# A change to a kernel

A Trainium2 kernel in raw Bass. Each change is traced through the code before it is run; then its result is given, and at the end why.

## The inputs

From the reference program:

~~~python
D_MODEL = 1024
BATCH = 1
SEQ = 256
DEPTH = 1
N_MEM = 256
D_MIX = D_MODEL
D_MLSTM = D_MIX // 2
N_MLSTM_HEADS = 4
MLSTM_HEAD_DIM = D_MLSTM // N_MLSTM_HEADS
MLSTM_CHUNK = 128
CONV_WIDTH = 5
D_GMLP = D_MIX - D_MLSTM
N_GMLP_GROUPS = 4
GMLP_GROUP_DIM = D_GMLP // N_GMLP_GROUPS
GMLP_CHUNK = 128
N_GATES = 4 * N_MLSTM_HEADS
PROJ_COLS = 4 * D_MLSTM + N_GATES + 2 * D_GMLP
N_XATTN_HEADS = 4
XATTN_HEAD_DIM = D_MODEL // N_XATTN_HEADS
N_EXPERT_GROUPS = 4
EXPERTS_PER_GROUP = 8
N_EXPERTS = N_EXPERT_GROUPS * EXPERTS_PER_GROUP
TOP_K_IN_GROUP = 2
D_EXPERT = D_MODEL // 2
MOE_BLOCK = 128
RMS_EPS = 1e-6
LN_EPS = 1e-5
NEG_INIT = -1e30
DEPTH_2 = 2
N_BRANCHES = 3
NORM_EPS = 1e-6
D_HYENA = 512
HYENA_EMB_DIM = 33
HYENA_FILTER_ORDER = 64
HYENA_FAST_DECAY_PCT = 0.3
HYENA_SLOW_DECAY_PCT = 1.5
HYENA_DECAY_TARGET = 1e-2
GLA_HEADS = 4
GLA_KEY_DIM = 512
GLA_VALUE_DIM = 512
GLA_HEAD_K = GLA_KEY_DIM // GLA_HEADS
GLA_HEAD_V = GLA_VALUE_DIM // GLA_HEADS
GLA_CHUNK = 64
def setup_inputs(seed=0):
    out = dict(first_inputs(seed))
    for name, value in second_inputs(seed + 1).items():
        if name != "x":
            out[name + "_2"] = value
    return out
def setup_inputs(seed=0):
    import zlib
    import numpy as np
    out = dict(_drawn_inputs(seed))
    spreads = {}
    factors = {'conv_b': 4.993, 'b_rg': 8.0, 'ln_v_b': 5.698}
    for name, (base, spread) in spreads.items():
        noise = np.random.default_rng([zlib.crc32(name.encode()), seed]).standard_normal(out[name].shape)
        drawn = base * np.exp(spread * noise) if base else spread * noise
        out[name] = jnp.asarray(drawn.astype(out[name].dtype))
    for name, factor in factors.items():
        out[name] = (out[name] * factor).astype(out[name].dtype)
    return out
~~~

## The kernel

This version passes the check below. Parts that the changes do not touch are left out, as marked.

~~~python
import concourse.bass as bass
from concourse import mybir
import contextlib
import numpy as np
F32 = mybir.dt.float32
F32R = mybir.dt.float32r
BF16 = mybir.dt.bfloat16
I32 = mybir.dt.int32
ALU = mybir.AluOpType
ACT = mybir.ActivationFunctionType
AX = mybir.AxisListType
T = 256
# ... lines 13 to 17 left out
GROUPS = 16
UNITS_PER_GROUP = 12
U_B2 = U_MOE + GROUPS * UNITS_PER_GROUP
# ... lines 21 to 40 left out
CON = {}
_n = 0
for _name, _w in [("ident", 128), ("ones", 128), ("le", 128), ("ge", 128), ("lt", 128),
                  ("mf", 128), ("mb", 128), ("onehot", 512), ("iota", 64), ("cf", 130), ("cb", 130),
                  ("m1", 128), ("m2", 64), ("edge", 64), ("lrone", 1)]:
    CON[_name] = _n
    _n += _w
N_CON = _n
def constants():
# ... lines 50 to 52 left out
    def put(name, a):
        c[:a.shape[0], CON[name]:CON[name] + a.shape[1]] = a
    put("ident", (s == t).astype(np.float32))
    put("ones", np.ones((128, 128), np.float32))
    put("le", (s <= t).astype(np.float32))
# ... lines 58 to 65 left out
    put("iota", np.broadcast_to(np.arange(64, dtype=np.float32)[None], (128, 64)))
    le = (s <= t).astype(np.float32)
    cf = np.concatenate([le - le[:, 63:64], le[:, 63:64], 1.0 - le[:, 63:64]], axis=1)
# ... lines 69 to 73 left out
    for a in (0, 64):
        m1[a:a + 64, a:a + 64] = le[:64, :64]
# ... lines 76 to 107 left out
class Signal:
    def __init__(self, nc, name, step=1):
        self.sem, self.step, self.n, self.at, self.known = nc.alloc_semaphore(name), step, 0, {}, False
    def up(self, *event):
        self.n += self.step
        if event:
            assert self.at.setdefault(event, self.n) == self.n, (self.sem.name, event)
        return self.sem, self.step
# ... lines 116 to 119 left out
    def now(self):
        return self.sem, self.n
class Port:
    def __init__(self, engine=None):
        self.engine, self.met, self.chunk = engine, {}, 0
    def wait_ge(self, sem, value):
        if self.met.get(sem.name, 0) < value:
            self.met[sem.name] = value
            if self.engine:
                self.engine.wait_ge(sem, value)
    def then_inc(self, sem, step):
        return self
    def matmul(self, *a, **k):
        return self.engine.matmul(*a, **k) if self.engine else self
    def transpose(self, *a):
        return self.engine.transpose(*a) if self.engine else self
    def activation(self, *a, **k):
        return self.engine.activation(*a, **k) if self.engine else self
# ... lines 138 to 141 left out
    def tensor_scalar(self, *a):
        return self.engine.tensor_scalar(*a) if self.engine else self
    def scalar_tensor_tensor(self, *a):
        return self.engine.scalar_tensor_tensor(*a) if self.engine else self
    def tensor_copy(self, *a):
        return self.engine.tensor_copy(*a) if self.engine else self
# ... lines 148 to 173 left out
BASE = 16896
# ... lines 175 to 185 left out
CON_WIDTH = {"iota": 64, "onehot": 512, "cf": 130, "cb": 130, "m2": 64, "edge": 64, "lrone": 1}
# ... lines 187 to 196 left out
def homes():
# ... lines 198 to 206 left out
    assert u == U_B2 + R
# ... lines 208 to 210 left out
class Region:
    def __init__(self, nc, start, end):
        self.nc, self.o, self.end = nc, start, end
    def __call__(self, name, shape, dt=F32, keep=True):
# ... lines 215 to 220 left out
        assert self.o <= self.end, (name, self.o, self.end)
        return t
class Memory:
    def __init__(self, nc):
        def at(name, shape, off, dt=F32):
            return nc.alloc_sbuf_tensor_at(name, shape, dt, offset=off)
        fix = Region(nc, BASE, 229344)
        self.X = fix("X", [128, 2, 1024])
        HA_AT = fix.o
        self.HA = fix("HA", [128, 8, 256], F32R)
        LA_AT = fix.o
        self.LA = fix("LA", [128, 8, 256], F32R)
        HB_AT = fix.o
        self.HB = fix("HB", [128, 8, 256], F32R)
        LB_AT = fix.o
        self.LB = fix("LB", [128, 8, 256], F32R)
# ... lines 237 to 242 stand in the diff
        self.JNK = fix("JNK", [128, 2, 512], BF16)
        self.DIAG = fix("DIAG", [128, 2, 128])
        self.RING = fix("RING", [128, R, 2048], keep=False)
        self.RINGL = fix("RINGL", [128, R, 2048], F32R)
        Z, ZEND = fix.o, fix.end
        self.P = [nc.alloc_psum_tensor(f"P{i}", [128, 512], F32) for i in range(8)]
        z = Region(nc, Z, ZEND)
# ... lines 250 to 275 left out
        self.DN = z("DN", [128, 4])
        self.QX = at("QX", [128, 4, 256], Z + 16384)
        self.PX = at("PX", [128, 2, 2, 256], Z + 28672)
        self.PTX = at("PTX", [128, 2, 256], Z + 32768)
        K1_AT = ZEND - 8192
        WF_AT = Z + 34816
        WR_AT = WF_AT + 16384
        assert WR_AT + 8192 <= K1_AT - 8192
# ... lines 284 to 298 stand in the diff
        self.HF = z("HF", [128, 2, 2, 512])
        self.HBI = z("HBI", [1, 512])
        self.XTMP = z("XTMP", [128, 512])
        self.W3 = z("W3", [64, 1024])
        assert z.o == WR_AT
        self.ZP = z("ZP", [33, 256])
        self.W1 = z("W1", [33, 64])
# ... lines 306 to 330 left out
        assert WF_AT + 4096 + 16384 <= K1_AT - 8192
# ... lines 332 to 382 left out
        assert SM_AT + 8192 <= K1_AT
# ... lines 384 to 402 left out
        self.free = {b: [] for b in range(8)}
        self.bank = {}
        self.held = set()
        self.turn, self.misc = 0, 0
    def con(self, name, a=0, b=None, p=128):
        c = CON[name]
# ... lines 409 to 417 left out
    def next_bank(self, event, hold=False):
        while self.turn % 4 in self.held:
            self.turn += 1
        b = self.turn % 4
        self.turn += 1
        if hold:
            self.held.add(b)
        self.bank[event] = b
# ... lines 426 to 430 left out
    def begin(self):
        self.free = {b: [] for b in range(8)}
        self.held = set()
        self.turn, self.misc = 0, 0
def plain(ap):
    return ap.bitcast(F32)
# ... lines 437 to 441 left out
class Signals:
    def __init__(self, nc):
        self.every = []
        def signal(name, step=1):
# ... lines 446 to 450 left out
        self.turn = signal("turn")
        self.product = signal("product")
        self.gathered = signal("gathered")
        self.combined = signal("combined")
        self.gen_p = signal("gen_p")
        self.hi = signal("hi")
        self.square = signal("square")
# ... lines 458 to 460 left out
        self.evac = signal("evac")
# ... lines 462 to 468 left out
        self.scale = signal("scale")
        self.norm_lo = signal("norm_lo")
        self.act_lo = signal("act_lo")
        self.drain = signal("drain")
# ... lines 473 to 499 left out
def hi_half(e, m, s, c):
# ... lines 501 to 503 left out
    elif c >= B2:
# ... lines 505 to 510 left out
def lo_half(e, m, s, c):
    e.wait_ge(*s.hi[c])
    e.tensor_tensor(m.lo(c), m.raw(c), plain(m.hi(c)), ALU.subtract).then_inc(*s.lo_of(c).up(c))
# ... lines 514 to 517 left out
def square(e, m, s, x, column, scale, *event, width=512):
    n = s.square.n
    e.wait_ge(s.square.sem, n - 1)
    e.activation(m.JNK[:, n % 2 if n > 1 else 0, 0:width], x, ACT.Square, bias=0.0, scale=scale,
                 accum_out=column).then_inc(*s.square.up(*event))
def mean_square(e, m, s, tag, t, n):
    square(e, m, s, m.X[:, t, n * 512:(n + 1) * 512], m.SM[:, 200 + 2 * t + n:201 + 2 * t + n], (1.0 / D) ** 0.5, tag, t, n)
# ... lines 525 to 537 left out
    e.activation(y, y, ACT.Exp, scale=-0.5).then_inc(*s.root.up(tag, t))
# ... lines 539 to 544 left out
    e.scalar_tensor_tensor(a, y, mean, y, ALU.mult, ALU.mult).then_inc(*s.rstd.up("step", tag, t))
# ... lines 546 to 552 left out
def rstd_diagonal(e, m, s, tag, t, before=None):
# ... lines 554 to 569 left out
        m.free[b] = [(s.norm_lo, (tag, t, 4 * i + 3))]
# ... lines 571 to 576 left out
def norm_lo(e, m, s, tag, hi, lo, gain, t, i):
    ta = slice(t * 128, (t + 1) * 128)
    e.wait_ge(*s.norm_hi[tag, t, 4 * i + 3])
    for q in range(4):
        k = 4 * i + q
        e.scalar_tensor_tensor(lo[:, k, ta], m.P[4 + 2 * t + i][:, q * 128:(q + 1) * 128], m.par(gain, k),
                               plain(hi[:, k, ta]), ALU.mult, ALU.subtract).then_inc(*s.norm_lo.up(tag, t, k))
# ... lines 584 to 606 left out
    m.free[b] = [freed]
# ... lines 608 to 659 left out
        m.free[b] = [freed(1)]
def stream_tile(e, m, s, c0, j, t, a, freed, pairs=(0, 1, 2, 3)):
# ... lines 662 to 667 left out
    elif j == 3:
        p.then_inc(*s.stream.up("t0", c0 + j))
    if j == 3:
        m.free[b] = [freed]
# ... lines 672 to 711 left out
        e.tensor_tensor(v, v, m.LNG[:, :], ALU.mult).then_inc(*s.gained.up("mult", t))
# ... lines 713 to 715 left out
def tensor_mixer(e, m, s):
# ... lines 717 to 751 left out
    p.then_inc(*s.turn.up("columns"))
    m.free[7] = [(s.drain, ("columns",))]
# ... lines 754 to 783 left out
    y = Operand(m.HA, m.LA, lambda k, t: (s.act_hi, ("y", k)), lambda k, t: (s.act_lo, ("y", k)))
# ... lines 785 to 795 left out
def tensor_scores(e, m, s, h):
# ... lines 797 to 806 left out
    m.free[4] = [(s.drain, ("weights", h))]
# ... lines 808 to 814 left out
    m.free[5] = [(s.drain, ("exponents", h))]
def tensor_numerators(e, m, s, h):
# ... lines 817 to 825 left out
    m.free[b] = [(s.evac, ("caug", h))]
    e.wait_ge(*s.drain["weights", h])
# ... lines 828 to 833 left out
    m.free[6] = [(s.drain, ("outs", h))]
# ... lines 835 to 838 left out
    m.free[7] = [(s.drain, ("inters", h))]
# ... lines 840 to 845 left out
def tensor_heads(e, m, s, p_):
# ... lines 847 to 854 left out
    p.then_inc(*s.turn.up("heads", p_))
    m.free[b] = [(s.act_lo, ("y", 2 * p_ + 1))]
# ... lines 857 to 869 left out
    m.free[b] = [(s.drain, ("gmlp", 2 * half + 1))]
def scalar_mixer(e, m, s):
# ... lines 872 to 899 left out
    for t, landed in enumerate((s.mem0_in, s.mem1_in)):
        for n in range(2):
            e.wait_ge(*landed[0])
            square(e, m, s, m.MEM[:, t, n * 512:(n + 1) * 512], m.SM[:, 200 + 2 * t + n:201 + 2 * t + n],
# ... lines 904 to 928 left out
    e.activation(rt, rt, ACT.Exp, scale=-1.0).then_inc(*s.func.up("exp f"))
# ... lines 930 to 945 left out
    e.activation(rt, rt, ACT.Exp, scale=-1.0).then_inc(*s.func.up("row scales"))
# ... lines 947 to 1031 left out
    bank = m.P[m.bank[QK_CHUNK[i]]]
# ... lines 1033 to 1055 left out
    e.activation(y, y, ACT.Exp, scale=-0.5).then_inc(*s.func.up("root", *tag))
def scalar_weights(e, m, s, h):
    e.wait_ge(*s.drain["exponents", h])
    e.activation(m.MN[:, h % 2, :], m.MN[:, h % 2, :], ACT.Exp).then_inc(*s.func.up("weights", h))
# ... lines 1060 to 1075 left out
def scalar_head_square(e, m, s, h):
    e.wait_ge(*s.drain["out", h])
    for t in range(2):
        square(e, m, s, m.HS[:, t, h * 128:(h + 1) * 128], m.SM[:, 4 + h * 2 + t:5 + h * 2 + t], 1.0, "head", h, t, width=128)
def scalar_heads(e, m, s, p):
    e.wait_ge(*s.turn["heads", p])
# ... lines 1082 to 1090 left out
def vector_mixer(e, m, s):
# ... lines 1092 to 1096 left out
    e.wait_ge(*s.square["mix", 0, 0])
# ... lines 1098 to 1108 left out
    e.wait_ge(*s.square["mix", 1, 0])
# ... lines 1110 to 1120 left out
    for t in range(2):
        e.wait_ge(*s.square["mem", t, 1])
# ... lines 1123 to 1140 left out
    e.scalar_tensor_tensor(m.FG[:, :, :], m.FG[:, :, :], 0.0, m.RT1[:, :, :], ALU.min, ALU.subtract).then_inc(*s.vec.up("lf"))
# ... lines 1142 to 1152 left out
    e.tensor_tensor(m.IG[:, :, :], m.IG[:, :, :], m.RT1[:, :, :], ALU.subtract).then_inc(*s.vec.up("u"))
# ... lines 1154 to 1174 left out
    e.wait_ge(*s.turn["columns"])
# ... lines 1176 to 1191 left out
    for t in range(2):
        e.wait_ge(*s.vec["rstd", "ln"])
        e.tensor_scalar(m.GV[:, t, :], m.GV[:, t, :], m.SM[:, 24 + 2 * t:25 + 2 * t], m.SM[:, 2 + t:3 + t],
                        ALU.subtract, ALU.mult).then_inc(*s.vec.up("centred", t))
# ... lines 1196 to 1226 left out
def vector_square(e, m, s, t):
    e.tensor_tensor_reduce(m.JNK[:, 1, :], m.X[:, t, 512:1024], m.X[:, t, 512:1024], 1.0 / D, 0.0, ALU.mult, ALU.add,
                           m.SM[:, 201 + 2 * t:202 + 2 * t]).then_inc(*s.square_v.up(t))
def vector_norm_root(e, m, s, tag, t, before):
    e.wait_ge(*s.square[tag, t, 1])
# ... lines 1232 to 1234 left out
def vector_conv(e, m, s, i):
    out = m.QK[:, i, :]
    e.wait_ge(*s.evac["qk", i])
    for j in (0, 1, 3, 4):
        if j:
            e.wait_ge(*s.conv.now)
# ... lines 1241 to 1252 left out
def vector_weights(e, m, s, h):
# ... lines 1254 to 1270 left out
    e.wait_ge(*s.func["weights", h])
# ... lines 1272 to 1274 left out
    p.then_inc(*s.drain.up("weights", h))
# ... lines 1276 to 1294 left out
def vector_head_norm(e, m, s, p):
    ss = m.SM[:, 4 + 4 * p:8 + 4 * p]
    e.wait_ge(*s.square["head", 2 * p + 1, 1])
# ... lines 1298 to 1307 left out
def vector_heads(e, m, s, p):
    e.wait_ge(*s.act_hi["y", 2 * p + 1])
    for q in (2 * p, 2 * p + 1):
        e.scalar_tensor_tensor(m.LA[:, q, :], m.P[m.bank["heads", p]][:, (q % 2) * 256:(q % 2) * 256 + 256],
                               m.par("g_head", q), plain(m.HA[:, q, :]), ALU.mult, ALU.subtract).then_inc(*s.act_lo.up("y", q))
def vector_gated(e, m, s, half):
# ... lines 1314 to 1318 left out
    for g in (2 * half, 2 * half + 1):
        e.wait_ge(*s.act_hi["y", 4 + g])
        e.tensor_tensor(m.LA[:, 4 + g, :], m.GU[:, g, :], plain(m.HA[:, 4 + g, :]),
                        ALU.subtract).then_inc(*s.act_lo.up("y", 4 + g))
# ... lines 1323 to 1326 left out
def sync_attend(e, m, s, A):
# ... lines 1328 to 1347 left out
    e.wait_ge(*s.act_lo["att", 7])
# ... lines 1349 to 1360 left out
def tensor_attend(e, m, s):
# ... lines 1362 to 1371 left out
    m.free[b] = [(s.drain, ("bias",))]
# ... lines 1373 to 1383 left out
    att = Operand(m.HB, m.LB, lambda k, t: (s.act_hi, ("att", k)), lambda k, t: (s.act_lo, ("att", k)))
    step = lambda j: stream_rows(e, m, s, (57, 58, 59, 60), j, att, lambda t: (s.drain, ("attended", t, 0)))
# ... lines 1386 to 1409 left out
    m.free[b] = [(s.evac, ("att exp", h))]
def tensor_att_turn(e, m, s, h):
# ... lines 1412 to 1418 left out
    p.then_inc(*s.turn.up("att", h))
    m.free[6] = [(s.drain, ("att turned", h))]
def tensor_att_out(e, m, s, h):
# ... lines 1422 to 1430 left out
    m.free[7] = [(s.act_lo, ("att", 2 * h + 1))]
# ... lines 1432 to 1475 left out
def scalar_att_exp(e, m, s, h):
    sm = m.SM[:, 160 + 8 * (h % 2):168 + 8 * (h % 2)]
    e.wait_ge(*s.vec["att max", h])
    if h > 1:
        e.wait_ge(*s.turn["att", h - 2])
    for t in range(2):
        p = e.activation(m.PX[:, h % 2, t, :], m.P[4 + h % 2][:, t * 256:(t + 1) * 256], ACT.Exp, bias=sm[:, 2 + t:3 + t],
                         scale=XS, accum_out=sm[:, 4 + t:5 + t])
# ... lines 1484 to 1489 left out
def vector_attend(e, m, s):
# ... lines 1491 to 1510 left out
    e.tensor_tensor(m.WRL[:, :, :], m.WR[:, :, :], plain(m.WRH[:, :, :]), ALU.subtract).then_inc(*s.vec.up("wrl"))
# ... lines 1512 to 1521 left out
    e.wait_ge(*s.square["moe", 0, 1])
# ... lines 1523 to 1545 left out
def vector_att_turn(e, m, s, h):
    e.wait_ge(*s.turn["att", h])
# ... lines 1548 to 1550 left out
def vector_att_out(e, m, s, h):
    e.wait_ge(*s.act_hi["att", 2 * h + 1])
    for k in range(2):
        e.tensor_tensor(m.LB[:, 2 * h + k, :], m.P[7][:, k * 256:(k + 1) * 256], plain(m.HB[:, 2 * h + k, :]),
                        ALU.subtract).then_inc(*s.act_lo.up("att", 2 * h + k))
def tensor_route_lower(e, m, s):
    for t in range(2):
        e.wait_ge(*s.drain["attended", t, 0])
    for i in range(2):
# ... lines 1560 to 1567 left out
        p.then_inc(*s.turn.up("route", i))
        m.free[b] = [(s.act_lo, ("route", 2 * i + 1))]
def tensor_route_upper(e, m, s, t):
    e.wait_ge(*s.drain["attended", t, 1])
    for i in range(2):
# ... lines 1573 to 1578 left out
        p.then_inc(*s.turn.up("route", t, i))
        m.free[b] = [(s.act_lo, ("route", 5 + 2 * i, t))]
def tensor_route(e, m, s):
    b = m.next_bank("logits")
    assert b != 1
# ... lines 1584 to 1587 left out
    for k in range(8):
        if k < 4:
            hi, lo = m.RXH[:, k, :], m.RXL[:, k, :]
            e.wait_ge(*s.act_lo["route", k])
        else:
# ... lines 1593 to 1595 left out
            for t in range(2):
                e.wait_ge(*s.act_lo["route", k, t])
# ... lines 1598 to 1602 left out
    m.free[b] = [(s.evac, ("logits",))]
# ... lines 1604 to 1608 left out
    p.then_inc(*s.turn.up("logits"))
# ... lines 1610 to 1616 left out
    e.matmul(m.P[1][:, 192:224], m.ONB[:, :], m.MB[:, 1, :], start=False, stop=True).then_inc(*s.product.up("places"))
    m.free[1] = [(s.count, ("ready",))]
def scalar_route_lower(e, m, s):
    for i in range(2):
        e.wait_ge(*s.turn["route", i])
# ... lines 1622 to 1627 left out
def scalar_route_upper(e, m, s, t, q):
    k = 4 + q
    e.wait_ge(*s.turn["route", t, 1])
# ... lines 1631 to 1652 left out
def gpsimd_route(e, m, s):
# ... lines 1654 to 1659 left out
    e.tensor_tensor(m.NLO[:, 1, :], m.XN[:, :], plain(m.NHI[:, 1, :]), ALU.subtract).then_inc(*s.gained.up("moe"))
# ... lines 1661 to 1671 left out
def vector_route_lower(e, m, s):
    for i in range(2):
        for q in range(2):
            k = 2 * i + q
            e.wait_ge(*s.act_hi["route", 2 * i + 1])
            e.scalar_tensor_tensor(m.RXL[:, k, :], m.P[4 + i][:, q * 256:(q + 1) * 256], m.par("g_moe", k),
                                   plain(m.RXH[:, k, :]), ALU.mult, ALU.subtract).then_inc(*s.act_lo.up("route", k))
def vector_route_upper(e, m, s, t, q):
    k, ta = 4 + q, slice(t * 128, (t + 1) * 128)
    e.wait_ge(*s.act_hi["route", 5 + q // 2 * 2, t])
    e.scalar_tensor_tensor(m.RUL[:, q, ta], m.P[6 - 2 * t + q // 2][:, (q % 2) * 128:(q % 2) * 128 + 128],
                           m.par("g_moe", k), plain(m.RUH[:, q, ta]), ALU.mult, ALU.subtract).then_inc(*s.act_lo.up("route", k, t))
# ... lines 1684 to 1688 left out
def numbered(e, m, s, rest, tag):
    shape = list(rest.shape)
    io = m.con("iota", 0, shape[2]).unsqueeze(1).broadcast_to(shape)
# ... lines 1692 to 1696 left out
def one_hot(e, m, s, rest, index, hot, tag):
    shape = list(rest.shape)
    io = m.con("iota", 0, shape[2]).unsqueeze(1).broadcast_to(shape)
    e.wait_ge(*s.vec["first", tag])
    e.tensor_tensor(hot, io, spread(index, *shape), ALU.is_equal).then_inc(*s.vec.up("hot", tag))
def vector_route(e, m, s):
    e.wait_ge(*s.square["moe", 1, 1])
# ... lines 1704 to 1709 left out
    e.scalar_tensor_tensor(m.NLO[:, 0, :], m.X[:, 0, :], m.SM[:, 12:13], plain(m.NHI[:, 0, :]), ALU.mult,
                           ALU.subtract).then_inc(*s.norm_lo.up("moe", 0))
    e.wait_ge(*s.turn["logits"])
# ... lines 1713 to 1734 left out
    e.tensor_tensor(tmg, groups, spread(gm, 128, 2, 4), ALU.subtract).then_inc(*s.vec.up("group gaps"))
# ... lines 1736 to 1751 left out
    e.wait_ge(*s.product["places"])
    e.wait_ge(*s.vec["not chosen"])
    e.tensor_tensor(g32(1), m.P[1][:, 128:192].rearrange("p (t c) -> p t c", t=2), g32(1), ALU.add).then_inc(*s.vec.up("places"))
def vector_route_weights(e, m, s):
    max1, max2, ohg, tmg, tm = (route_small(m, 4, 8 * i, 8) for i in range(5))
    pt, qd, w1, w2 = (route_row(m, 3, 2 * i + 2)[:, 2 * i:2 * i + 2] for i in range(4))
    one, two, weights = route_32(m, ONE), route_32(m, TWO), route_32(m, 5)
    e.tensor_tensor(tm, max2, max1, ALU.subtract).then_inc(*s.vec.up("gaps"))
# ... lines 1760 to 1776 left out
    for t in range(2):
        e.tensor_scalar(weights[:, t, :], one[:, t, :], w1[:, t:t + 1], None, ALU.mult).then_inc(*s.vec.up("weight 1", t))
        e.wait_ge(*s.vec["weight 1", t])
        e.scalar_tensor_tensor(weights[:, t, :], two[:, t, :], w2[:, t:t + 1], weights[:, t, :], ALU.mult,
                               ALU.add).then_inc(*s.vec.up("weight", t))
    e.wait_ge(*s.vec["weight", 1])
    e.scalar_tensor_tensor(route_32(m, 2), route_32(m, 1), float(CAP), weights, ALU.is_ge, ALU.mult).then_inc(*s.vec.up("left over"))
# ... lines 1784 to 1788 left out
def sync_experts(e, m, s, A):
    e.wait_ge(*s.product["places"])
    e.wait_ge(*s.vec["places"])
# ... lines 1792 to 1816 left out
def tensor_experts(e, m, s):
    tensor_prepare(e, m, s, 0, 2)
    tensor_prepare(e, m, s, 0, 3)
    for g in range(GROUPS):
        G = g // 2 + 1
        for kp in range(4):
            tensor_products(e, m, s, g, 0, kp)
            if g == 0 and kp < 3:
                tensor_prepare(e, m, s, 0, 4 + kp)
            elif g and G < GROUPS // 2 and kp % 2:
                tensor_prepare(e, m, s, G, (6 if g % 2 else 1) + kp // 2)
            elif kp % 2 == 0:
                tensor_filter(e, m, s, *filter_step(g, kp // 2))
        for kp in range(4):
            tensor_products(e, m, s, g, 1, kp)
            if g == 0:
                tensor_prepare(e, m, s, *((0, 7), (0, 8), (1, 1), (1, 2))[kp])
            elif G < GROUPS // 2 and kp % 2 and not (g % 2 and kp == 3):
                tensor_prepare(e, m, s, G, (8 if g % 2 else 3) + kp // 2)
            elif kp % 2 == 0:
                tensor_filter(e, m, s, *filter_step(g, 2 + kp // 2))
# ... lines 1838 to 1840 left out
        elif g < GROUPS - 1:
# ... lines 1842 to 1848 left out
        p.then_inc(*s.turn.up("hidden", g))
        m.free[b] = [(s.evac, ("hidden", g))]
        if g % 2 == 0 and G < GROUPS // 2:
# ... lines 1852 to 1856 left out
        if g == GROUPS - 2:
            tensor_combine(e, m, s, g)
            tensor_general(e, m, s)
def tensor_prepare(e, m, s, G, step):
    if step in (2, 3, 4, 5):
# ... lines 1862 to 1873 left out
        p.then_inc(*s.gathered.up(G, q))
        m.free[b] = [(s.drain, ("xt", G, q))]
    if step in (7, 8):
        b = m.next_misc(("swt", G, step - 7))
        e.wait_ge(*s.vec["slot weights", G])
        for sig, event in m.free[b]:
            e.wait_ge(*sig[event])
# ... lines 1881 to 1887 stand in the diff
    e.wait_ge(*s.landed[m.home[u]][u])
    e.wait_ge(*s.drain["xt", G, kp])
    for sig, event in m.free[which]:
        e.wait_ge(*sig[event])
    for q in range(2):
        k = 2 * kp + q
        for x in range(2):
            c = (g % 2) * 128 + x * 64
            p = e.matmul(m.P[which][x * 64:(x + 1) * 64, :], m.XT[:, r, k, c:c + 64],
                         w[:, x * 1024 + q * 512:x * 1024 + q * 512 + 512], start=k == 0, stop=k == 7)
    p.then_inc(*s.unit.up(u))
    if kp == 3:
        m.free[which] = [(s.drain, ("hidden", g))] if which else [(s.evac, ("silu", g))]
def tensor_down(e, m, s, g, k):
    u = first_unit(g) + 8 + k
    w = m.slot[m.home[u]]
    e.wait_ge(*s.landed[m.home[u]][u])
    e.wait_ge(*s.evac["hidden", g])
    for n in range(2):
        for sig, event in m.free[2 + n]:
            e.wait_ge(*sig[event])
        for x in range(2):
            p = e.matmul(m.P[2 + n][x * 64:(x + 1) * 64, :], m.HT[:, k, x * 64:(x + 1) * 64],
# ... lines 1911 to 1932 stand in the diff
        b = m.next_misc(("sine", l, i))
        if i == 0:
            e.wait_ge(*s.hw1_in[l])
            e.wait_ge(*s.zpos_in[0])
        else:
            e.wait_ge(*s.hw2_in[l])
            e.wait_ge(*s.func["sine", l, 0])
# ... lines 1940 to 1943 left out
        m.free[b] = [(s.drain, ("sine", l, i))]
# ... lines 1945 to 1953 left out
        m.free[b] = [(s.drain, ("taps", l, t, n))]
# ... lines 1955 to 1968 left out
        m.free[b] = [(s.evac, ("filter", l, kind, h))]
# ... lines 1970 to 1977 left out
        m.free[b] = [(s.drain, ("gain", n))]
def scalar_experts(e, m, s):
# ... lines 1980 to 1982 left out
    for g in range(GROUPS):
        G = g // 2 + 1
# ... lines 1985 to 1987 left out
        if g % 2 and G < GROUPS // 2:
# ... lines 1989 to 1991 left out
        if g % 2 and G < GROUPS // 2:
# ... lines 1993 to 1996 left out
        if g:
            e.wait_ge(*s.turn["hidden", g - 1])
        e.activation(m.GS[:, :], m.P[0][:, :], ACT.Silu).then_inc(*s.evac.up("silu", g))
        e.wait_ge(*s.turn["hidden", g])
        if g:
            e.wait_ge(*s.unit[first_unit(g) - 1])
        e.activation(m.HT[:, :, :], m.P[m.bank["hidden", g]][:, :].rearrange("p (k s) -> p k s", k=4),
                     ACT.Copy).then_inc(*s.evac.up("hidden", g))
        scalar_filter(e, m, s, *filter_step(g, 4))
        scalar_filter(e, m, s, *filter_step(g, 5))
# ... lines 2007 to 2021 stand in the diff
        e.activation(m.FA[:, :], m.FA[:, :], ACT.Sin).then_inc(*s.func.up("sine", l, i - 6))
    if 22 <= i < 26:
        kind, h = (i - 22) // 2, i % 2
        e.wait_ge(*s.product["filter", l, kind, h])
        e.wait_ge(*s.unit[first_unit(7)])
        e.activation((m.K1 if l else m.K0W)[:, kind, h, :], m.P[m.bank["spectrum", l, kind, h]][:, :],
                     ACT.Copy).then_inc(*s.evac.up("filter", l, kind, h))
def gpsimd_experts(e, m, s):
    gpsimd_general(e, m, s)
    e.wait_ge(*s.evac["filter", 0, 1, 1])
    e.wait_ge(*s.combined[GROUPS - 2, 1, 1])
    e.tensor_copy(m.K0[:, :, :, :], m.K0W[:, :, :, :]).then_inc(*s.gained.up("filter"))
def vector_experts(e, m, s):
    vector_prepare(e, m, s, 0, 1)
    most = route_row(m, 6, 1)
    e.tensor_reduce(most, m.P[1][:, 192:224], AX.X, ALU.max).then_inc(*s.count.up("most"))
    e.wait_ge(*s.count["most"])
    e.tensor_copy(m.CNT[:, 0:1], most).then_inc(*s.count.up("ready"))
    for step in (2, 3, 4, 5):
        vector_prepare(e, m, s, 0, step)
# ... lines 2042 to 2047 stand in the diff
        for which in range(2):
# ... lines 2049 to 2056 stand in the diff
        if g == 0:
            vector_prepare(e, m, s, 1, 3)
            vector_prepare(e, m, s, 1, 4)
        elif g < GROUPS - 1:
            vector_combine(e, m, s, g - 1)
        if g % 2 == 0 and G < GROUPS // 2:
            vector_prepare(e, m, s, G, 5)
        vector_filter(e, m, s, *filter_step(g, 4))
        vector_filter(e, m, s, *filter_step(g, 5))
# ... lines 2066 to 2072 stand in the diff
def vector_prepare(e, m, s, G, step):
    pair = slice(4 * G, 4 * G + 4)
    if step == 1:
        e.wait_ge(*s.vec["places"])
        e.wait_ge(*s.gained["moe"])
        if G:
            e.wait_ge(*s.gathered[G - 1, 3])
            e.wait_ge(*s.vec["slot weights", G - 1])
        for t in range(2):
            p = e.tensor_tensor(m.SS[:, t, :].rearrange("p (e c) -> p e c", e=4),
                                m.con("iota").unsqueeze(1).broadcast_to([128, 4, 64]),
                                spread(route_32(m, 1)[:, t, pair], 128, 4, 64), ALU.is_equal)
        p.then_inc(*s.vec.up("slots", G))
    if step in (2, 3, 4, 5):
        q = step - 2
        e.wait_ge(*s.gathered[G, q])
        if G > 1:
            e.wait_ge(*s.unit[first_unit(2 * G - 3) + 7])
        if G % 2:
            e.wait_ge(*s.unit[39])
        e.tensor_tensor(m.XT[:, G % 2, 2 * q:2 * q + 2, :], m.P[m.bank["xt", G, q]][:, :].rearrange("p (k s) -> p k s", k=2),
                        spread(m.PARS[:, PAR["g_moe"] + 2 * q:PAR["g_moe"] + 2 * q + 2], 128, 2, 256),
                        ALU.mult).then_inc(*s.drain.up("xt", G, q))
    if step == 6:
        if G:
            e.wait_ge(*s.turn["swt", G - 1, 1])
        e.wait_ge(*s.vec["weight", 1])
        e.wait_ge(*s.vec["slots", G])
# ... lines 2101 to 2106 stand in the diff
            vector_combine_part(e, m, s, g, t, n)
def vector_combine_part(e, m, s, g, t, n):
    v = m.X[:, t, n * 512:(n + 1) * 512]
    e.wait_ge(*s.combined[g, t, n])
    e.tensor_tensor(v, m.P[m.bank["combined", g, t, n]][:, :], v, ALU.add).then_inc(*s.drain.up("moe", g, t, n))
def vector_filter(e, m, s, l, i):
    if 0 <= i < 7 or 8 <= i < 15:
# ... lines 2114 to 2142 left out
    if i in (20, 21):
# ... lines 2144 to 2151 left out
        e.tensor_tensor(m.HF[:, 1, t, :], m.HF[:, 0, t, :], m.HF[:, 1, t, :], ALU.subtract).then_inc(*s.vec.up("odd", l, t))
# ... lines 2153 to 2159 left out
def sync_general(e, m, s, A):
    e.wait_ge(*s.count["ready"])
    with e.overflow(m.CNT[0:1, 0:1], CAP):
        e.wait_ge(*s.combined[GROUPS - 2, 1, 1])
# ... lines 2164 to 2173 left out
def tensor_general(e, m, s):
    e.wait_ge(*s.count["ready"])
    with e.overflow(m.CNT[0:1, 0:1], CAP):
        e.wait_ge(*s.drain["moe", GROUPS - 2, 1, 1])
# ... lines 2178 to 2227 left out
def vector_general(e, m, s):
    e.wait_ge(*s.count["ready"])
    with e.overflow(m.CNT[0:1, 0:1], CAP):
        e.wait_ge(*s.combined[GROUPS - 2, 1, 1])
        e.wait_ge(*s.evac["filter", 1, 1, 1])
        e.wait_ge(*s.gained["moe"])
        for t in range(2):
            p = e.tensor_tensor(m.XN2[:, t, :], plain(m.NHI[:, t, :]), plain(m.NLO[:, t, :]), ALU.add)
# ... lines 2236 to 2290 left out
def sync_end(e, m, s, A):
# ... lines 2292 to 2296 left out
    e.wait_ge(*s.out.now)
# ... lines 2298 to 2308 left out
        m.free[b] = [(s.norm_lo, ("raw " + tag, t, 4 * i + 3))]
def tensor_between(e, m, s):
    g = GROUPS - 1
# ... lines 2312 to 2316 left out
def tensor_layer(e, m, s, l):
    mix, ffn = f"mix{l}", f"ffn{l}"
# ... lines 2319 to 2321 left out
    for t in range(2):
        for j in range(4):
            if (t, j) == (0, 3 if l else 1):
                if l:
                    raw_turn(e, m, s, "mix1", 1, [(s.resid, (0, 1, 1, n)) for n in range(2)])
                else:
                    raw_turn(e, m, s, "mix0", 1, [(s.drain, ("moe", GROUPS - 1, 1, n)) for n in range(2)])
            stream_tile(e, m, s, chunk("v"), j, t, raw, (s.evac, ("vv", l, t)))
    step = lambda j: stream_rows(e, m, s, range(chunk("g"), chunk("g") + 4), j, raw, lambda t: (s.evac, ("go", l, t)))
# ... lines 2331 to 2361 left out
    gate = lambda which, i: stream_t(e, m, s, chunk(which, 3 * (i // 2) + i % 2), a, (s.evac, ("sigmoid", l, which, i)))
    pool = Operand(m.PH, m.PL, lambda k, t: (s.act_hi, ("pool", l, k)), lambda k, t: (s.act_lo, ("pool", l, k)))
    gla = Operand(m.GH, m.GL, lambda k, t: (s.act_hi, ("gla", l, k)), lambda k, t: (s.act_lo, ("gla", l, k)))
    hy = Operand(m.HH, m.HL, lambda k, t: (s.act_hi, ("hy", l, k)), lambda k, t: (s.act_lo, ("hy", l, k)))
    branch = lambda which, x, p: stream_t(e, m, s, chunk(which, 3 * p + 2), x,
                                          (s.merged if which == "pb" else s.drain, (l, which, p)), kt=4, parts=2)
# ... lines 2368 to 2394 left out
    y = Operand(m.HB, m.LB, lambda k, t: (s.act_hi, ("merged", l, k)), lambda k, t: (s.act_lo, ("merged", l, k)))
# ... lines 2396 to 2416 left out
            stream_tile(e, m, s, chunk("ffn"), j, t, raw, (s.evac, ("bn", l, t)))
# ... lines 2418 to 2427 left out
    for t, j in ((0, 0), (0, 1), (0, 2), (1, 0), (0, 3), (1, 1), (1, 2), (1, 3)):
# ... lines 2429 to 2434 left out
        elif j == 3:
# ... lines 2436 to 2438 left out
def tensor_pool(e, m, s, l):
    for i in range(2):
# ... lines 2441 to 2448 left out
        m.free[6 + i] = [(s.act_lo, ("pool", l, 2 * i + 1))]
# ... lines 2450 to 2458 left out
        m.free[b] = [(s.drain, ("decay", l, t, d))]
# ... lines 2460 to 2469 left out
        m.free[b] = [(s.evac, ("gla k", l, h, d))]
def tensor_gla_scores(e, m, s, l, h):
# ... lines 2472 to 2477 left out
    p.then_inc(*s.turn.up("gla k", l, h))
# ... lines 2479 to 2490 left out
    m.free[4] = [(s.drain, ("gla scores", l, h))]
# ... lines 2492 to 2498 left out
    m.free[5] = [(s.evac, ("gla state", l, h))]
def tensor_gla_out(e, m, s, l, h):
    hc = slice(h * 128, (h + 1) * 128)
    for t in range(2):
        e.wait_ge(*s.vec["gla weights", l, h])
# ... lines 2504 to 2511 left out
def tensor_gla_turn(e, m, s, l):
    e.wait_ge(*s.vec["zv", l, 11])
    for t in range(2):
# ... lines 2515 to 2518 left out
        p.then_inc(*s.turn.up("zv", l, t))
        m.free[4 + t] = [(s.evac, ("zv", l, t))]
    for i in range(2):
# ... lines 2522 to 2528 left out
        p.then_inc(*s.turn.up("gla", l, i))
        m.free[6 + i] = [(s.act_lo, ("gla", l, 2 * i + 1))]
# ... lines 2531 to 2540 left out
        m.free[b] = [(s.drain, ("spectrum", l, h, kind))]
# ... lines 2542 to 2553 left out
def tensor_ffn_turn(e, m, s, l, t):
    e.wait_ge(*s.evac["bn", l, t])
    for i in range(4):
# ... lines 2557 to 2562 left out
        if t and i % 2:
            p.then_inc(*s.turn.up("bt", l, i // 2))
            m.held.discard(b)
            m.free[b] = [(s.evac, ("bt", l, i // 2))]
def tensor_down_tile(e, m, s, l, i, t):
    c, ta = down_chunk(l, i), slice(t * 128, (t + 1) * 128)
    for n in range(2):
# ... lines 2570 to 2576 left out
        e.wait_ge(*s.act_lo["ffn", l, i])
# ... lines 2578 to 2596 left out
def scalar_layer(e, m, s, l):
    mix, ffn = f"mix{l}", f"ffn{l}"
    chunk = lambda name, i=0: chunk_of(l, name, i)
    before = (l - 1, 1)
    hi_until(e, m, s, chunk("g", 2))
    scalar_raw(e, m, s, mix, "mix_pre1" if l else "gfin", 1)
    if l == 0:
        for t in range(2):
            for n in range(2):
                e.wait_ge(*s.drain["moe", GROUPS - 1, t, n])
# ... lines 2607 to 2668 left out
        e.activation(v, v, ACT.Exp, scale=-1.0).then_inc(*s.func.up("exp decay", l, t))
# ... lines 2670 to 2673 left out
    for h in range(4):
        qe, ke = ((m.QE, m.KE), (m.QE2, m.KE2))[h % 2]
        for d in range(2):
# ... lines 2677 to 2680 left out
            e.wait_ge(*s.act_lo["pool", l, 3])
# ... lines 2682 to 2684 left out
        e.wait_ge(*s.turn["gla k", l, h])
# ... lines 2686 to 2700 left out
    for t in range(2):
        for h in range(4):
            p = e.activation(m.CVT4[:, 4 * t + h, :], m.P[6 + t][:, h * 128:(h + 1) * 128], ACT.Square,
                             accum_out=m.SM[:, 4 + 4 * t + h:5 + 4 * t + h])
# ... lines 2705 to 2709 left out
    for t in range(2):
        e.wait_ge(*s.turn["zv", l, t])
        e.activation(m.ZVN[:, t, :], m.P[4 + t][:, :], ACT.Copy).then_inc(*s.evac.up("zv", l, t))
    for i in range(2):
        e.wait_ge(*s.turn["gla", l, i])
# ... lines 2715 to 2721 left out
    for i in range(2):
        e.wait_ge(*s.drain["wave", l, i])
        e.wait_ge(*s.turn["gla", l, 1])
# ... lines 2725 to 2764 left out
    for i in range(22):
        c, r = up_chunk(l, i), i % 2
        hi_until(e, m, s, c + 5)
        if i == 0:
            for j in range(2):
                e.wait_ge(*s.turn["bt", l, j])
# ... lines 2771 to 2784 left out
        if i > 1:
            e.wait_ge(*s.act_lo["ffn", l, i - 2])
# ... lines 2787 to 2810 left out
def scalar_beside(e, m, s, l, n):
    if n > 2:
        scalar_hyena(e, m, s, l, n - 3)
    elif n == 1:
# ... lines 2815 to 2832 left out
    bank = m.P[m.bank[c]]
# ... lines 2834 to 2843 left out
def scalar_gate(e, m, s, l, which, i):
    p = i // 2
    c = chunk_of(l, which, 3 * p + i % 2)
    hi_until(e, m, s, c + 5)
    e.wait_ge(*s.stream[c])
    if p > 1:
        e.wait_ge(*s.merged[l, which, p - 2])
    elif which != "pb":
        e.wait_ge(*s.merged[l, "pb" if which == "gb" else "gb", p + 2])
    e.activation(m.GSB[:, p % 2, i % 2, :], m.P[m.bank[c]][:, 0:256], ACT.Sigmoid).then_inc(*s.evac.up("sigmoid", l, which, i))
def scalar_post(e, m, s, l, w, t, n, bank):
    square(e, m, s, bank[:, :], m.SM[:, 224 + 2 * t + n:225 + 2 * t + n], (1.0 / D) ** 0.5, f"post{l}{w}", t, n)
def scalar_ffn_root(e, m, s, l, t):
    for n in range(2):
        e.wait_ge(*s.resid[l, 0, t, n])
        mean_square(e, m, s, f"ffn{l}", t, n)
    rstd_root(e, m, s, f"ffn{l}", t)
def gpsimd_between(e, m, s):
    lo_half(e, m, s, B2)
    lo_half(e, m, s, B2 + 3)
def gpsimd_layer(e, m, s, l):
# ... lines 2865 to 2871 stand in the diff
    for c in low:
        if c >= chunk_of(l, "g"):
            lo_half(e, m, s, c)
    e.wait_ge(*s.stream[chunk_of(l, "g", 3)])
    e.memset(m.QPC[:, :, :], 0.0).then_inc(*s.cleared_p.up("QPC", l, 0))
    for g in range(4):
        n, step, src = 272, 1, m.PXP[:, g, :]
# ... lines 2879 to 2894 left out
    for h in range(2):
        e.wait_ge(*s.vec["spectrum", l, h])
        e.tensor_tensor(m.YY[:, 0, h, :], m.YY[:, 0, h, :], m.TMP[:, 0, :], ALU.subtract).then_inc(*s.waved.up("y", l, h, 0))
# ... lines 2898 to 2908 left out
def vector_between(e, m, s):
    g = GROUPS - 1
# ... lines 2911 to 2924 left out
def vector_post(e, m, s, l, w, t, n, bank):
    e.wait_ge(*s.square[f"post{l}{w}", t, n])
# ... lines 2927 to 2929 left out
def vector_post_tile(e, m, s, l, w, t, bank):
    tag = f"post{l}{w}"
    e.wait_ge(*s.square[tag, t, 1])
# ... lines 2933 to 2944 left out
def vector_layer(e, m, s, l):
    mix, ffn = f"mix{l}", f"ffn{l}"
# ... lines 2947 to 2951 left out
    for t in range(2):
        e.wait_ge(*s.square[mix, t, 1])
# ... lines 2954 to 2982 left out
    for g in range(4):
        e.wait_ge(*s.act_hi["pool", l, g // 2 * 2 + 1])
        e.scalar_tensor_tensor(m.PL[:, g, :], m.P[6 + g // 2][:, (g % 2) * 256:(g % 2) * 256 + 256],
                               m.par(f"pool_s{l}", g), plain(m.PH[:, g, :]), ALU.mult,
                               ALU.subtract).then_inc(*s.act_lo.up("pool", l, g))
# ... lines 2988 to 3014 left out
    for h in range(4):
        e.wait_ge(*s.act_hi["gla", l, h // 2 * 2 + 1])
        e.scalar_tensor_tensor(m.GL[:, h, :], m.P[6 + h // 2][:, (h % 2) * 256:(h % 2) * 256 + 256], m.par(f"gla_norm{l}"),
                               plain(m.GH[:, h, :]), ALU.mult, ALU.subtract).then_inc(*s.act_lo.up("gla", l, h))
# ... lines 3019 to 3026 left out
    for i in range(2):
# ... lines 3028 to 3030 left out
        for c in (2 * i, 2 * i + 1):
            e.wait_ge(*s.act_hi["hy", l, c])
            e.tensor_tensor(m.HL[:, c, :], m.X0[:, c, :], plain(m.HH[:, c, :]), ALU.subtract).then_inc(*s.act_lo.up("hy", l, c))
    vector_branch(e, m, s, l, "gb", 2)
    vector_branch(e, m, s, l, "gb", 3)
    for p in range(4):
        vector_branch(e, m, s, l, "hb", p)
        e.wait_ge(*s.stream[chunk("gb", 11)])
        for k in (2 * p, 2 * p + 1):
            e.wait_ge(*s.act_hi["merged", l, k])
            e.tensor_tensor(m.LB[:, k, :], m.MG[:, p, (k % 2) * 256:(k % 2) * 256 + 256], plain(m.HB[:, k, :]),
                            ALU.subtract).then_inc(*s.act_lo.up("merged", l, k))
# ... lines 3043 to 3060 left out
    for i in range(22):
        c, r = up_chunk(l, i), i % 2
        lo_until(e, m, s, c + 5)
        for j in (0, 2):
            e.wait_ge(*(s.conv.now if j else s.evac["up", l, i]))
# ... lines 3066 to 3078 left out
        e.tensor_tensor(m.FL[:, i % 4, :], m.GEL[:, r, :], plain(m.FH[:, i % 4, :]),
                        ALU.subtract).then_inc(*s.act_lo.up("ffn", l, i))
# ... lines 3081 to 3094 left out
def vector_final_norm(e, m, s):
    for t in range(2):
        e.wait_ge(*s.square["final", t, 1])
# ... lines 3098 to 3113 left out
def vector_pool(e, m, s, l, g):
    x = m.PXP[:, g, 8:264]
    e.wait_ge(*s.pooled[l, g])
    e.scalar_tensor_tensor(x, pool_window(m, g), 1.0 / (2 << g), x, ALU.mult, ALU.subtract).then_inc(*s.vec.up("pooled", l, g))
# ... lines 3118 to 3122 left out
def vector_hyena(e, m, s, l, i):
# ... lines 3124 to 3126 left out
    for j in (0, 2):
        if j:
            e.wait_ge(*s.conv.now)
# ... lines 3130 to 3157 left out
def vector_gla_weights(e, m, s, l, h):
# ... lines 3159 to 3167 left out
    p.then_inc(*s.vec.up("gla weights", l, h))
def vector_branch(e, m, s, l, which, p):
    c = chunk_of(l, which, 3 * p + 2)
# ... lines 3171 to 3173 left out
    e.wait_ge(*s.evac["sigmoid", l, which, 2 * p + 1])
    if which == "pb":
        e.tensor_tensor(m.MG[:, p, :], m.P[m.bank[c]][:, :], g, ALU.mult).then_inc(*s.merged.up(l, which, p))
        return
    e.tensor_tensor(g, m.P[m.bank[c]][:, :], g, ALU.mult).then_inc(*s.drain.up(l, which, p))
    e.wait_ge(*s.drain[l, which, p])
    e.tensor_tensor(m.MG[:, p, :], m.MG[:, p, :], g, ALU.add).then_inc(*s.merged.up(l, which, p))
# ... lines 3181 to 3233 left out
def program(nc, A):
# ... lines 3235 to 3257 left out
    assert all(sig.n == sig.total for sig in s.every)
def host_arrays(I):
# ... lines 3260 to 3292 left out
    for g in range(GROUPS):
# ... lines 3294 to 3301 left out
        at = lambda n: c0 + L_AT[n]
# ... lines 3303 to 3322 left out
        up, dn = I["ffn_w_up_2"][l], kt(I["ffn_w_down_2"][l])
# ... lines 3324 to 3388 left out
~~~

## The check

Each version is built for the chip and then run in the instruction-level simulator with its race detector on. The run must end, and the outputs must be finite and agree with the reference within bounds. A version can fail by a data race, a semaphore race, a deadlock, NaN or inf, wrong values, a read of memory that it has not written, or a refusal by the build. The simulator fills memory that was never written with NaN and refuses most reads of bytes that still belong to an earlier tile.

## Change 1, to the kernel above

~~~diff
--- before.py
+++ after.py
@@ -237,6 +237,7 @@
         WH_AT = fix.o
         self.WH = fix("WH", [128, NH, 1024], F32R)
         self.PARS = fix("PARS", [128, N_PAR])
+        CONS_AT = fix.o
         self.CONS = fix("CONS", [128, N_CON])
         self.SM = fix("SM", [128, 240])
         self.CNT = fix("CNT", [128, 8], I32)
@@ -284,15 +285,17 @@
         z = Region(nc, Z, K1_AT - 8192)
         XT_AT = z.o
         self.XT = z("XT", [128, 2, 8, 256])
-        self.SWT = z("SWT", [128, 2, 2, 256])
+        self.ST = z("ST", [128, 2, 2, 256], F32R)
         GS_AT = z.o
         self.GS = z("GS", [128, 512])
         self.HT = z("HT", [128, 4, 128])
-        self.YS = z("YS", [128, 1024])
+        self.YSH = z("YSH", [128, 1024], F32R)
         self.SS = z("SS", [128, 2, 256], F32R)
         self.SW = z("SW", [128, 2, 256])
         self.RS = z("RS", [128, 7, 64])
         self.MB = z("MB", [128, 2, 32], BF16)
+        self.YSL = at("YSL", [128, 1024], CONS_AT + 4 * CON["le"], F32R)
+        assert CON["le"] + 1024 <= CON["iota"]
         assert z.o <= WF_AT
         z.o = WF_AT
         self.GF2 = z("GF2", [128, 1024], keep=False)
@@ -1881,7 +1884,7 @@
         for t in range(2):
             p = e.transpose(m.P[b][:, t * 128:(t + 1) * 128], m.SW[:, t, (step - 7) * 128:(step - 6) * 128], m.con("ident"))
         p.then_inc(*s.turn.up("swt", G, step - 7))
-        m.free[b] = [(s.evac, ("swt", G, step - 7))]
+        m.free[b] = [(s.drain, ("places", G, step - 7))]
 def tensor_products(e, m, s, g, which, kp):
     G, r, u = g // 2, (g // 2) % 2, first_unit(g) + 4 * which + kp
     w = m.slot[m.home[u]]
@@ -1911,22 +1914,22 @@
                          w[:, x * 1024 + n * 512:x * 1024 + n * 512 + 512], start=k == 0, stop=k == 3)
     p.then_inc(*s.unit.up(u))
     if k == 3:
-        m.free[2], m.free[3] = [(s.evac, ("y", g))], [(s.drain, ("y", g))]
+        m.free[2], m.free[3] = [(s.drain, ("y", g, 0))], [(s.drain, ("y", g, 1))]
 def tensor_combine(e, m, s, g):
     for t in range(2):
         for n in range(2):
             tensor_combine_part(e, m, s, g, t, n)
 def tensor_combine_part(e, m, s, g, t, n):
     b = m.next_misc(("combined", g, t, n))
-    e.wait_ge(*s.evac["swt", g // 2, g % 2])
-    if n:
-        e.wait_ge(*s.drain["y", g])
-    else:
-        e.wait_ge(*s.evac["y", g])
+    place = m.ST[:, (g // 2) % 2, g % 2, t * 128:(t + 1) * 128]
+    e.wait_ge(*s.drain["places", g // 2, g % 2])
+    e.wait_ge(*s.evac["y", g, n])
     for sig, event in m.free[b]:
         e.wait_ge(*sig[event])
-    e.matmul(m.P[b][:, :], m.SWT[:, (g // 2) % 2, g % 2, t * 128:(t + 1) * 128], m.YS[:, n * 512:(n + 1) * 512],
-             start=True, stop=True).then_inc(*s.combined.up(g, t, n))
+    e.matmul(m.P[b][:, :], place, m.YSH[:, n * 512:(n + 1) * 512], start=True, stop=False)
+    e.wait_ge(*s.drain["y", g, n])
+    e.matmul(m.P[b][:, :], place, m.YSL[:, n * 512:(n + 1) * 512], start=False,
+             stop=True).then_inc(*s.combined.up(g, t, n))
     m.free[b] = [(s.drain, ("moe", g, t, n))]
 def tensor_filter(e, m, s, l, i):
     if i in (0, 8):
@@ -2007,15 +2010,25 @@
         e.wait_ge(*s.unit[first_unit(g) + 11])
         if g:
             e.wait_ge(*s.combined[g - 1, 1, 1])
-        e.activation(m.YS[:, 0:512], m.P[2][:, :], ACT.Copy).then_inc(*s.evac.up("y", g))
+        e.wait_ge(*s.evac["weights", g // 2, g % 2])
+        for n in range(2):
+            e.activation(m.YSH[:, n * 512:(n + 1) * 512], m.P[2 + n][:, :], ACT.Copy,
+                         scale=slot_weight(m, g)).then_inc(*s.evac.up("y", g, n))
         if g == GROUPS - 2:
             scalar_general(e, m, s)
+def slot_weight(m, g):
+    c = 184 + 2 * ((g // 2) % 2) + g % 2
+    return m.SM[:, c:c + 1]
 def scalar_prepare(e, m, s, G, step):
     h = step - 7
     e.wait_ge(*s.turn["swt", G, h])
+    e.wait_ge(*s.square.now)
+    if G:
+        e.wait_ge(*s.evac["weights", G - 1, h])
     if G > 1:
-        e.wait_ge(*s.combined[2 * G - 3, 1, 1])
-    e.activation(m.SWT[:, G % 2, h, :], m.P[m.bank["swt", G, h]][:, 0:256], ACT.Copy).then_inc(*s.evac.up("swt", G, h))
+        e.wait_ge(*s.drain["y", 2 * G - 4 + h, 1])
+    e.activation(m.JNK[:, h, 0:256], m.P[m.bank["swt", G, h]][:, 0:256], ACT.Copy,
+                 accum_out=slot_weight(m, 2 * G + h)).then_inc(*s.evac.up("weights", G, h))
 def scalar_filter(e, m, s, l, i):
     if i in (6, 14):
         e.wait_ge(*s.vec["sine", l, i - 6])
@@ -2042,6 +2055,8 @@
     vector_route_weights(e, m, s)
     vector_prepare(e, m, s, 0, 6)
     vector_prepare(e, m, s, 1, 1)
+    vector_prepare(e, m, s, 0, 7)
+    vector_prepare(e, m, s, 0, 8)
     vector_prepare(e, m, s, 1, 2)
     for g in range(GROUPS):
         G = g // 2 + 1
@@ -2049,8 +2064,10 @@
             for kp in range(4):
                 if kp % 2 == 0:
                     vector_filter(e, m, s, *filter_step(g, 2 * which + kp // 2))
-                elif g and G < GROUPS // 2 and (g % 2 == 0 or (which, kp) == (0, 1)):
-                    vector_prepare(e, m, s, G, 6 if g % 2 else 1 + 2 * which + kp // 2)
+                elif g and G < GROUPS // 2 and g % 2 == 0:
+                    vector_prepare(e, m, s, G, 1 + 2 * which + kp // 2)
+                elif g and G < GROUPS // 2 and (which, kp) != (0, 3):
+                    vector_prepare(e, m, s, G, {(0, 1): 6, (1, 1): 7, (1, 3): 8}[which, kp])
         e.wait_ge(*s.evac["silu", g])
         e.wait_ge(*s.unit[first_unit(g) + 7])
         e.tensor_tensor(m.GS[:, :], m.P[1][:, :], m.GS[:, :], ALU.mult).then_inc(*s.drain.up("hidden", g))
@@ -2066,7 +2083,11 @@
         e.wait_ge(*s.unit[first_unit(g) + 11])
         if g:
             e.wait_ge(*s.combined[g - 1, 1, 1])
-        e.tensor_copy(m.YS[:, 512:1024], m.P[3][:, :]).then_inc(*s.drain.up("y", g))
+        for n in range(2):
+            e.wait_ge(*s.evac["y", g, n])
+            e.scalar_tensor_tensor(m.YSL[:, n * 512:(n + 1) * 512], m.P[2 + n][:, :], slot_weight(m, g),
+                                   plain(m.YSH[:, n * 512:(n + 1) * 512]), ALU.mult,
+                                   ALU.subtract).then_inc(*s.drain.up("y", g, n))
         if g == GROUPS - 2:
             vector_combine(e, m, s, g)
             vector_general(e, m, s)
@@ -2101,6 +2122,13 @@
         e.tensor_tensor(m.SW[:, :, :].rearrange("p t (e c) -> p t e c", e=4),
                         plain(m.SS[:, :, :]).rearrange("p t (e c) -> p t e c", e=4),
                         spread(route_32(m, 5)[:, :, pair], 128, 2, 4, 64), ALU.mult).then_inc(*s.vec.up("slot weights", G))
+    if step in (7, 8):
+        h = step - 7
+        e.wait_ge(*s.evac["weights", G, h])
+        if G > 1:
+            e.wait_ge(*s.combined[2 * G - 4 + h, 1, 1])
+        e.tensor_scalar(m.ST[:, G % 2, h, :], m.P[m.bank["swt", G, h]][:, 0:256], 0.0, None,
+                        ALU.is_gt).then_inc(*s.drain.up("places", G, h))
 def vector_combine(e, m, s, g):
     for t in range(2):
         for n in range(2):
@@ -2865,7 +2893,7 @@
     low = [c for c in sorted(LOW_ON_POOL) if chunk_of(l, "v") <= c < chunk_of(l, "ffn")]
     tail = [c for c in sorted(LOW_ON_POOL) if c >= chunk_of(1, "v") and c < chunk_of(1, "g")] if l == 0 else []
     e.wait_ge(*(s.stream[chunk_of(0, "ffn", 61)] if l else s.unit[U_B2 - 1]))
-    e.wait_ge(*(s.act_lo["ffn", 0, 21] if l else s.drain["y", GROUPS - 1]))
+    e.wait_ge(*(s.act_lo["ffn", 0, 21] if l else s.drain["y", GROUPS - 1, 1]))
     e.memset(m.ATT[:, :, :], 0.0).then_inc(*s.cleared_p.up("ATT", l))
     e.memset(m.PXP[:, :, 0:8], 0.0)
     e.memset(m.PXP[:, :, 264:272], 0.0).then_inc(*s.cleared_p.up("PXP", l))
~~~

### Trace

1. Hunks in order.
 - `CONS_AT` names the offset of `CONS`.
 - `SWT` becomes `ST` (F32R) and `YS` becomes `YSH` (F32R), shapes unchanged. `YSL` [128, 1024] F32R is laid over `CONS` from column `CON["le"]`.
 - The swt bank is freed by `drain["places", G, h]`. Banks 2 and 3 are freed by `drain["y", g, 0/1]`.
 - `tensor_combine_part` issues two matmuls, `YSH` then `YSL`, with waits on places and y.
 - Scalar scales both halves into `YSH`. `slot_weight` is SM columns 184..187. `scalar_prepare` writes `JNK` and an accumulator.
 - Vector gets prepare steps 7 and 8 before the loop and in odd groups, and writes `YSL` twice per group.
 - The pool engine waits for `drain["y", 15, 1]`.

2. Space. `ST` is 2*2*256*4 = 4096 bytes, as `SWT` was, and `YSH` is 4096, as `YS` was. Offsets in the region do not move. `YSL` allocates no new bytes.

3. Which constants are overwritten? Running sum: ident 0, ones 128, le 256, ge 384, lt 512, mf 640, mb 768, onehot 896, iota 1408. `YSL` covers 256..1279, so the assert reads 1280 <= 1408 and holds. Lost are le, ge, lt, mf, mb and the first 384 onehot columns. Still needed by printed expert code: ident (below 256) and iota (1408 up), both outside. The block matrices m1, m2, cf, cb and edge also sit above 1408. Whether a layer reads le or mf later stands in left-out lines; the printed lines show no such read.

4. Is the first `YSL` write ordered after constant readers? Vector at g=0 waits for `unit[first_unit(0) + 11]`. TensorE's matmuls complete in issue order per the Trainium skill (TensorE page), so its routing matmuls issued earlier are done. The expert products also depend on gathered tokens, hence on the routing places. No printed reader is left open.

5. The algebra. The swt bank holds rows = slots of group h and 256 token columns. A slot holds at most one token, so `accum_out` over 256 columns gives exactly that slot's weight, and 0 for an empty slot. Does the bf16 `JNK` spoil it? The accumulator adds fp32 results (ScalarE tables page of the Trainium skill), so no. `is_gt` 0.0 gives a 0/1 placement, exact in F32R. Rows match: down products put expert x at partitions x*64, the same order as `c = (g % 2) * 128 + x * 64`. `YSH` = rounded w*y and `YSL` = w*y - `YSH`, so the two accumulated products restore the weighted value.

6. Operand legality. `scalar_tensor_tensor` takes one PSUM tensor, one [128,1] SBUF scalar and one SBUF tensor: a single PSUM tensor input, allowed. `tensor_scalar` reads PSUM and writes SBUF. The activation takes its scale as a [128,1] operand, a form ScalarE provides. Output columns are 512, one bank. `start=True, stop=False` then `start=False, stop=True` target one bank with no other group between them on that bank.

7. Weight columns. For G=0, h=0,1: columns 184, 185. G=1: 186, 187. G=2 reuses 184 and 185. Reader of 184 is g=0, both engines. `scalar_prepare(2, 7)` waits for `drain["y", 2*2-4+0, 1]` = `drain["y", 0, 1]`, which itself follows `evac["y", 0, 1]`. G=7, h=1: `drain["y", 11, 1]`, and (11//2)%2 = 1, 11%2 = 1, column 187, the same as G=7, h=1. Closed. Printed SM uses are 160..175 and 200 up, clear of 184..187.

8. `JNK`. First writes wait for `s.square.now`, every earlier square. (G, h) waits for `evac["weights", G-1, h]`, the previous writer of that half. Later layer squares only wait on `square`. Is the last weights write of G=7 open against them? Scalar itself waits for `evac["weights", g // 2, g % 2]` before each `YSH`, so it is complete.

9. `ST` reuse. G=2, h=0 waits for `combined[0, 1, 1]`; h=1 for `combined[1, 1, 1]`. Those are the last matmuls on `ST[:, 0, h]`, since t and n loop to (1,1). G=7, h=1 waits for `combined[11, 1, 1]`. Correct slot. Place writes to matmul reads are closed by `drain["places", ...]`.

10. `YSH` and `YSL` reuse. Both engines wait for `combined[g-1, 1, 1]`, whose increment sits on the second matmul, so reads of both tiles are done. RAW: `evac["y", g, n]` guards `YSH`, `drain["y", g, n]` guards `YSL`. The pair for g=15 is waited under the new names.

11. PSUM conflict? Scalar reads bank 2 then signals; vector reads bank 2 after it while scalar may read bank 3. Different banks. Swt bank: vector waits `evac["weights", G, h]`. Next TensorE writes wait for the vector drains on banks 2, 3 and the swt bank. Closed.

12. Deadlock at the start. Vector: (0,6), (1,1), (0,7), (0,8), (1,2). TensorE issues (0,7), (0,8), then (1,2), needing slot weights 0 and slots 1, both issued by vector before its new wait. XT for G=0 was drained in steps 2..5. Vector's (0,7) needs scalar's `weights`, which needs the transposes and ScalarE's own earlier squares. Scalar's call position is left out.

13. Deadlock in g=3, G=2. TensorE: 6 at (0,1), 7 at (0,3), 8 at (1,1). Vector: 6 at (0,1), filter at (1,0), 7 at (1,1), filter at (1,2), 8 at (1,3). Vector's step 7 follows the transpose that TensorE issued two sub-steps earlier, and `combined[0,1,1]` is past. `drain["y", 1, 1]` for scalar (2,8) is from two groups back. The misc bank of (2,7) is now freed later than before; a filter at (1,0) needing that bank would close a cycle, but banks 0 to 3 serve the products, and the printed names leave several for misc. The rotation and scalar's interleaving are left out, so this remains a residual risk. g=14 and 15 have G=8 and no prepares. Dictionary keys reached are (0,1), (1,1), (1,3) only, as (0,3) is excluded.

14. Semaphore counts. `evac["y", ...]` and `evac["weights", ...]` come from scalar only, `drain["y"/"places", ...]` from vector only, each a strict FIFO queue per the Trainium skill, so counts name single increments.

15. Weighing: no printed line yields a fault. The riskiest access is `YSL` over the constants, closed for the printed uses by the column range 256..1279 and by the unit and combined waits. What is left is an unseen later reader of those columns and the bank rotation. The forecast is a pass.

Verdict before the run: it passes the check (chance of passing: 75 in 100).

### Result

The version passed the check. It also gave the right result on a Trainium2 chip.

## Why change 1 passed

A near version failed with a data race:

~~~text
PsumBankConflict: PSUM bank conflict (core 0): Activation READ(P5) and the earlier DVE READ(P5) both use PSUM bank 5, partitions 0-31, and nothing orders them: the earlier instruction is DVE instruction #409 and engine Activation is only synchronized with DVE instructions through #406.
Prior Instruction I-4479 : DVE TensorScalarPtr wait:S[turn]>=15 out=[dt.float32r@ST_94_set:[[1024, 128], [1, 256]]] in=[dt.float32@P5_set:[[512, 128], [1, 256]], 0] op0=AluOpType.is_gt reverse0=False op1=AluOpType.bypass reverse1=False apply_transpose=False is_tensor_scalar_addr=False is_scalar_tensor_tensor=False is_tensor_tensor_scan=False negate_second_output=False  update:S[drain]++1
[cut]
~~~

From that version to this one:

~~~diff
--- before.py
+++ after.py
@@ -1885,5 +1885,5 @@
             p = e.transpose(m.P[b][:, t * 128:(t + 1) * 128], m.SW[:, t, (step - 7) * 128:(step - 6) * 128], m.con("ident"))
         p.then_inc(*s.turn.up("swt", G, step - 7))
-        m.free[b] = [(s.evac, ("weights", G, step - 7)), (s.drain, ("places", G, step - 7))]
+        m.free[b] = [(s.drain, ("places", G, step - 7))]
 def tensor_products(e, m, s, g, which, kp):
     G, r, u = g // 2, (g // 2) % 2, first_unit(g) + 4 * which + kp
@@ -2125,5 +2125,5 @@
     if step in (7, 8):
         h = step - 7
-        e.wait_ge(*s.turn["swt", G, h])
+        e.wait_ge(*s.evac["weights", G, h])
         if G > 1:
             e.wait_ge(*s.combined[2 * G - 4 + h, 1, 1])
~~~

The place most easily broken is the shared swt bank. Two engines now read it: ScalarE sums the weights in `e.activation(m.JNK[:, h, 0:256], ...)`, and VectorE builds `m.ST` with `ALU.is_gt`. The rule is in the PSUM page of the Trainium skill: two engines on one bank and quadrant at once collide, reads against reads included.

What keeps them apart is the vector wait `e.wait_ge(*s.evac["weights", G, h])`: the second read starts only when the first has completed.

The near version waited there for `s.turn["swt", G, h]`, which shows only that the transposes are done. The message prints that instruction: DVE `TensorScalarPtr` with `wait:S[turn]>=15`, reading P5 with `is_gt`, numbered I-4479. It reports an Activation READ(P5) that nothing orders with it. The Activation instruction is cut off, so that it is the weight sum of the same step is likely, not printed.

The wait also carries the reuse of the bank. `m.free[b]` now names only `drain["places", ...]`, but that increment follows `evac["weights", ...]`, so TensorE cannot overwrite the bank before either reader is done. The near version needed both entries in the list. The new version passed the simulator and, separately, gave the right result on a chip. The near version on a chip is not run.

The trace in hindsight. The forecast was right. Step 11 decided it: "Swt bank: vector waits `evac["weights", G, h]`", the line the near version lacked, though the step did not say that two reads alone collide.

Step 7 is false in "Printed SM uses are 160..175 and 200 up": printed lines also use columns such as 2, 4 upward, 12 and 24; all printed ones miss 184..187.

Step 8 is false in "every earlier square": `s.square` counts ScalarE's squares only, while `vector_square` writes `m.JNK[:, 1, :]` and raises `square_v`.

Steps 3, 4, 12 and 13 rested partly on left-out lines: later readers of the overwritten constants, the scalar call positions and the misc rotation. The pass settles these doubts for the checked run.

To carry over. When a change gives a PSUM bank a second reader on another engine, check that one reader waits for the other's completion, not only for the producer, and that the bank's release follows both.
